# A change to a kernel

A Trainium2 kernel in raw Bass. Each change is traced through the code before it is run; then its result is given, and at the end why.

## The inputs

From the reference program:

~~~python
D_MODEL = 1024
BATCH = 1
SEQ = 1024
DEPTH = 1
DEC_BATCH = 8
DEC_SEQ = 16
PAST_LEN = 1024
CHUNK = 64
N_HEADS = 8
HEAD_DIM = 64
ATTN_W = N_HEADS * HEAD_DIM
N_IDX_HEADS = 8
IDX_DIM = 64
TOPK_MAX = 256
CONV_CH = 512
CONV_K = 31
FFN_HIDDEN = -(-8 * D_MODEL // (3 * 256)) * 256
NUM_BUCKETS = 32
MAX_DISTANCE = 128
Q_BLOCK = 128
EPS = 1e-6
NEG = -1e30
IN_SIZES = (ATTN_W, ATTN_W, ATTN_W, N_IDX_HEADS * IDX_DIM, IDX_DIM, N_IDX_HEADS, 2 * CONV_CH, D_MODEL, D_MODEL)
IN_COLS = 3 * ATTN_W + N_IDX_HEADS * IDX_DIM + IDX_DIM + N_IDX_HEADS + 2 * CONV_CH + 2 * D_MODEL
kernel_name = "hybrid_dsa_conformer_stream_step"
_drawn_inputs = setup_inputs
def setup_inputs(seed: int = 0) -> dict:
    key = jax.random.key(seed)
    ks = jax.random.split(key, 26)
    f32 = jnp.float32
    def nrm(k, shape, scale):
        return jax.random.normal(k, shape, f32) * scale
    def gain(k, shape):
        return 1.0 + 0.05 * jax.random.normal(k, shape, f32)
    return {
        "x_prompt": nrm(ks[0], (BATCH, SEQ, D_MODEL), 1.0),
        "x_sample": nrm(ks[1], (DEC_BATCH, DEC_SEQ, D_MODEL), 1.0),
        "cache_k": nrm(ks[2], (DEPTH, DEC_BATCH, PAST_LEN, N_HEADS, HEAD_DIM), 1.0),
        "cache_v": nrm(ks[3], (DEPTH, DEC_BATCH, PAST_LEN, N_HEADS, HEAD_DIM), 1.0),
        "cache_idx_k": nrm(ks[4], (DEPTH, DEC_BATCH, PAST_LEN, IDX_DIM), 1.0),
        "state_conv": nrm(ks[5], (DEPTH, DEC_BATCH, CONV_K - 1, CONV_CH), 0.5),
        "rel_bias": nrm(ks[6], (NUM_BUCKETS, N_HEADS), 0.5),
        "norm_mix_g": gain(ks[7], (DEPTH, D_MODEL)),
        "w_in": nrm(ks[8], (DEPTH, D_MODEL, IN_COLS), D_MODEL ** -0.5),
        "q_norm_g": gain(ks[9], (DEPTH, HEAD_DIM)),
        "k_norm_g": gain(ks[10], (DEPTH, HEAD_DIM)),
        "idx_k_norm_g": gain(ks[11], (DEPTH, IDX_DIM)),
        "conv_dw_w": nrm(ks[12], (DEPTH, CONV_K, 1, CONV_CH), CONV_K ** -0.5),
        "conv_dw_b": nrm(ks[13], (DEPTH, CONV_CH), 0.02),
        "conv_ln_g": gain(ks[14], (DEPTH, CONV_CH)),
        "conv_ln_b": nrm(ks[15], (DEPTH, CONV_CH), 0.02),
        "w_conv_out": nrm(ks[16], (DEPTH, CONV_CH, D_MODEL), CONV_CH ** -0.5),
        "w_attn_out": nrm(ks[17], (DEPTH, ATTN_W, D_MODEL), ATTN_W ** -0.5),
        "w_out": nrm(ks[18], (DEPTH, D_MODEL, D_MODEL), D_MODEL ** -0.5),
        "norm_ffn_g": gain(ks[19], (DEPTH, D_MODEL)),
        "w_ffn_gate": nrm(ks[20], (DEPTH, D_MODEL, FFN_HIDDEN), D_MODEL ** -0.5),
        "w_ffn_up": nrm(ks[21], (DEPTH, D_MODEL, FFN_HIDDEN), D_MODEL ** -0.5),
        "w_ffn_down": nrm(ks[22], (DEPTH, FFN_HIDDEN, D_MODEL), FFN_HIDDEN ** -0.5),
    }
def setup_inputs(seed=0):
    import zlib
    import numpy as np
    out = dict(_drawn_inputs(seed))
    spreads = {}
    factors = {'q_norm_g': 8.0, 'conv_dw_b': 4.082, 'conv_ln_g': 2.869, 'conv_ln_b': 7.909}
    for name, (base, spread) in spreads.items():
        noise = np.random.default_rng([zlib.crc32(name.encode()), seed]).standard_normal(out[name].shape)
        drawn = base * np.exp(spread * noise) if base else spread * noise
        out[name] = __import__('jax').numpy.asarray(drawn.astype(out[name].dtype))
    for name, factor in factors.items():
        out[name] = (out[name] * factor).astype(out[name].dtype)
    return out
~~~

## The kernel

This version passes the check below. Parts that the changes do not touch are left out, as marked.

~~~python
import math
from contextlib import ExitStack
import numpy as np
import concourse.bass as bass
from concourse import mybir
F32 = mybir.dt.float32
F32R = mybir.dt.float32r
ALU = mybir.AluOpType
ACT = mybir.ActivationFunctionType
AX = mybir.AxisListType
P = 128
D = 1024
NP = 1024
NS, QS = 8, 16
PAST = 1024
NTOK = NP + NS * QS
NT = NTOK // P
PB = NP // P
G = 384
NG = NTOK // G
H, HD = 8, 64
HP = H // 2
AW = H * HD
CH = 512
CT = CH // P
CK = 31
HIST = CK - 1
FF = -(-8 * D // (3 * 256)) * 256
FT = FF // P
KD = D // P
TOPK = 256
CHUNK = 64
NB = 32
EPS = 1e-6
NEG = -1e30
TAKEN = -3e38
LS = PAST + NS * QS
RMIN = -(2 * P - 1)
RN = 3 * P
IDXC = H * HD
ISC = (HD ** -0.5) * (H ** -0.5)
UP = HIST + NP
US = HIST + QS
UW = UP + NS * US
SLAB = 53184
CONVO = 17088
def bucket_rows():
    rel = np.arange(RMIN, RMIN + RN)
    n = np.abs(rel)
    nf = np.maximum(n, 1).astype(np.float32)
    large = 8 + (np.log(nf / np.float32(8)) / np.float32(math.log(16)) * np.float32(8)).astype(np.int32)
    b = np.where(rel > 0, 16, 0) + np.where(n < 8, n, np.minimum(large, 15))
    return (b[None, :] == np.arange(NB)[:, None]).astype(np.float32)
class Chain:
    def __init__(self, eng, sem):
        self.eng, self.sem, self.n, self.base, self.i, self.per = eng, sem, 0, 0, None, 0
    def add(self, ins):
        ins.then_inc(self.sem, 1)
        self.n += 1
    def loop(self, i, per):
        self.base, self.n, self.i, self.per = self.base + self.n, 0, i, per
    def done(self, trips):
        assert self.n == self.per, (self.n, self.per)
        self.base, self.n, self.i = self.base + trips * self.per, 0, None
    def wait(self):
        at = self.base + self.n
        self.eng.wait_ge(self.sem, at if self.i is None else self.i * self.per + at)
    def link(self, ins):
        self.add(ins)
        self.wait()
def build(nc, A, O):
    with ExitStack() as ctx:
        sbuf0 = -(-nc.sbuf_base // 32) * 32
        ps = ctx.enter_context(nc.psum_tensor("ps", [P, 8 * 512], F32))
        def sem(name):
            return ctx.enter_context(nc.semaphore(name))
        at = [0]
        bufs = [0]
        def take(n, off=None):
            if off is None:
                off = at[0]
                at[0] += n
            return place(n, off, F32)
        def take_r(n, off):
            return place(n, off, F32R)
        def place(n, off, dtype):
            assert off + n <= SLAB
            bufs[0] += 1
            return nc.alloc_sbuf_tensor_at(f"buf{bufs[0]}", [P, n], dtype, offset=sbuf0 + 4 * off)[:]
        def bank(b, n=512, w=1):
            return ps[:, 512 * b:512 * (b + w - 1) + n]
        ident = take(P)
        ones = take(P)
        gmix = take(D)
        o_g = at[0]
        qg, kg = take(AW), take(AW)
        ikg = take(HD)
        small = take(400)
        iwN = take(NT * H).rearrange("p (t h) -> p t h", t=NT)
        delta = take(QS)
        newneg = take(P)
        mhalf = small[:, 0:16]
        ss = small[:, 16:32]
        ms = small[:, 32:48]
        rstd = small[:, 48:64]
        iwS = small[:, 64:72]
        cw = small[:, 72:72 + CT * CK].rearrange("p (j k) -> p j k", j=CT)
        cb = small[:, 196:200]
        lng = small[:, 200:204]
        lnb = small[:, 204:208]
        mx = small[:, 208:224]
        nmx = small[:, 224:240]
        sm = small[:, 240:256]
        rc = small[:, 256:272]
        m8 = small[:, 272:280]
        epsc = small[:, 280:281]
        per_d = small[:, 281:282]
# ... lines 118 to 121 left out
        rsq = small[:, 352:384]
        o_h = at[0]
        hT = take(KD * NTOK).rearrange("p (k t) -> p k t", k=KD)
        o_q = at[0]
        qT = take(HP * NTOK).rearrange("p (c t) -> p c t", c=HP)
        o_k = at[0]
        kT = take(HP * NTOK).rearrange("p (c t) -> p c t", c=HP)
        score = {b: take((b + 1) * P) for b in range(2, PB)}
        scoreS = take(LS)
        uT = take(CT * UW).rearrange("p (j t) -> p j t", j=CT)
        o_w = at[0]
        iqT = take(HP * NTOK, o_q).rearrange("p (c t) -> p c t", c=HP)
        wiq = take(KD * IDXC, o_k).rearrange("p (k c) -> p k c", k=KD)
# ... lines 135 to 137 left out
        ikcT = take(4 * PAST, o_w + 8 * PAST).rearrange("p (s t) -> p s t", s=4)
        o += 6 * PAST
        ikT = take(NTOK, o)
        o += NTOK
        rl = take(2 * LS, o_w + CONVO + NTOK).rearrange("p (s t) -> p s t", s=2)
        ikwN = take(NT * 72, o_w + 3 * LS).rearrange("p (t c) -> p t c", t=NT)
        ikn = take(NT * P, o_w + 3 * LS + NT * 72).rearrange("p (t c) -> p t c", t=NT)
        assert 3 * LS + NT * 72 + NT * P <= 6 * D
        iqS = take(H * P, o).rearrange("p (s h q) -> p s h q", s=NS, h=H)
        o += H * P
        wikw = take(KD * 72, o).rearrange("p (k c) -> p k c", k=KD)
        o += KD * 72
        SW = take(NS * P, o).rearrange("p (s t) -> p s t", s=NS)
        o += NS * P
        st = take(2 * CH, o).rearrange("p (s c) -> p s c", s=2)
        o += 2 * CH
        ikwT = take(NTOK, o)
        o += NTOK
        hhi = take_r(KD * NTOK, o_w).rearrange("p (k t) -> p k t", k=KD)
        hlo = take_r(KD * NTOK, o_h).rearrange("p (k t) -> p k t", k=KD)
        wcol = take(4 * KD * P, o_k).rearrange("p (s k c) -> p s k c", s=4, k=KD)
        wcollo = take_r(4 * KD * P, o_k).rearrange("p (s k c) -> p s k c", s=4, k=KD)
        wcolhi = take_r(4 * KD * P, o_q).rearrange("p (s k c) -> p s k c", s=4, k=KD)
        gb = take(2 * NTOK, o_w + KD * NTOK).rearrange("p (s t) -> p s t", s=2)
        wqkv = [take(KD * AW, o_w + KD * NTOK + 2 * NTOK).rearrange("p (k c) -> p k c", k=KD),
                take(KD * AW, o_w).rearrange("p (k c) -> p k c", k=KD)]
        o = o_w + KD * AW
        hs = take(3 * D, o).rearrange("p (s k t) -> p s k t", s=3, k=KD)
        raw = take(3 * AW, o + 3 * D).rearrange("p (s c) -> p s c", s=3)
        qn = take(3 * AW, o + 3 * D + 3 * AW).rearrange("p (s c) -> p s c", s=3)
        sqc = take(CT * NTOK, o_w + KD * D).rearrange("p (j t) -> p j t", j=CT)
        o = o_w + CONVO
        sigb = take(NTOK, o).rearrange("p (c t) -> p c t", c=NG)
        acc = take(NTOK, o)
        acc_pool = take(NTOK, o_w + (KD + 2) * NTOK + KD * AW)
        tap = take(NTOK, o + 2 * NTOK)
        acopy = take(NTOK, o + NTOK).rearrange("p (c t) -> p c t", c=NG)
# ... lines 175 to 179 left out
        NLOG = (PB - 2) * H
# ... lines 181 to 185 left out
        attnT = take(HP * NTOK, o_h + NT * AW).rearrange("p (c t) -> p c t", c=HP)
        lp = take(2 * LS, o_w).rearrange("p (s t) -> p s t", s=2)
        pT = take(2 * LS, o_w + 2 * LS).rearrange("p (s t) -> p s t", s=2)
        biasS = take(LS, o_w + 4 * LS)
        o = o_w + 5 * LS
        kcT = [take(HP * PAST, b).rearrange("p (c t) -> p c t", c=HP) for b in (o, o + 16 * AW)]
        vc = [take(8 * AW, b).rearrange("p (k c) -> p k c", k=8) for b in (o + 8 * AW, o_h)]
        o += 24 * AW
        lpP = [lp[:, 0], lp[:, 1], take(NP, o_g)]
        assert NP <= 2 * AW
        near = take(H * 2 * P, o + 2 * H * QS).rearrange("p (h j) -> p h j", h=H)
        maskS = take(2 * LS, o).rearrange("p (s t) -> p s t", s=2)
        nb = [gmix[:, 2 * P * e:2 * P * (e + 1)] for e in range(2)]
        mask0 = gmix[:, 4 * P:6 * P]
        o_s = o_k + HP * NTOK
        qbd = take(NS * HP * P, o_s).rearrange("p (s c m) -> p s c m", s=NS, c=HP)
        mergedT = take(KD * NTOK, o_q).rearrange("p (k t) -> p k t", k=KD)
        o = o_w + 5 * LS
        wab = take(2 * KD * P, o).rearrange("p (s k c) -> p s k c", s=2, k=KD)
        gt = take(4 * NTOK, o + 2 * KD * P).rearrange("p (s g t) -> p s g t", s=2, g=2)
        part = take(2 * 2 * G, o_w + LS + 2 * KD * P).rearrange("p (s g t) -> p s g t", s=2, g=2)
        attnhi = take_r(HP * NTOK, o_h).rearrange("p (c t) -> p c t", c=HP)
        attnlo = take_r(HP * NTOK, o_h + NT * AW).rearrange("p (c t) -> p c t", c=HP)
        chi = take_r(CT * NTOK, o_s).rearrange("p (j t) -> p j t", j=CT)
        clo = take_r(CT * UW, o_w - CT * UW).rearrange("p (j t) -> p j t", j=CT)[:, :, 0:NTOK]
        wabhi = take_r(2 * KD * P, o_w + LS).rearrange("p (s k c) -> p s k c", s=2, k=KD)
        wablo = take_r(2 * KD * P, o_w + 5 * LS).rearrange("p (s k c) -> p s k c", s=2, k=KD)
        wout = take(KD * D, o + 2 * KD * P + 4 * NTOK).rearrange("p (k c) -> p k c", k=KD)
        hs2 = take(3 * D, o_w - 3 * D).rearrange("p (s k t) -> p s k t", s=3, k=KD)
        xs = take(3 * D, o_w + KD * NTOK).rearrange("p (s d) -> p s d", s=3)
        x1 = take(NT * D, o_h).rearrange("p (t d) -> p t d", t=NT)
        h2hi = take_r(KD * NTOK, o_w).rearrange("p (k t) -> p k t", k=KD)
        h2lo = take_r(KD * NTOK, o_q).rearrange("p (k t) -> p k t", k=KD)
        o = o_s
        wraw = take(2 * 2 * D, o).rearrange("p (s n) -> p s n", s=2)
        wguhi = take_r(2 * 2 * D, o + 4 * D).rearrange("p (s n) -> p s n", s=2)
        sg = take(2 * G, o + 8 * D).rearrange("p (s t) -> p s t", s=2)
        fhi = take_r(2 * G, o + 8 * D + 2 * G).rearrange("p (s t) -> p s t", s=2)
        flo = take_r(2 * G, o + 8 * D + 4 * G).rearrange("p (s t) -> p s t", s=2)
        assert o + 8 * D + 6 * G <= o_w
        o = o_w + KD * NTOK
        ys = take(3 * D, o).rearrange("p (s d) -> p s d", s=3)
        wgulo = take_r(2 * 2 * D, o + 3 * D).rearrange("p (s n) -> p s n", s=2)
        wdraw = take(2 * D, o + 7 * D).rearrange("p (s n) -> p s n", s=2)
        wdlo = take_r(2 * D, o + 7 * D).rearrange("p (s n) -> p s n", s=2)
        wdhi = take_r(2 * D, o + 9 * D).rearrange("p (s n) -> p s n", s=2)
        units = [(b, h) for b in range(PB) for h in range(H)]
        s = {}
        def S(name):
            if name not in s:
                s[name] = sem(name)
            return s[name]
        block = ctx.enter_context(nc.Block())
        def tok(t, n=P):
            return bass.ds(t * n, n)
        NCONST = 15
        NGLU, NCOL = 2 * CT, 2 * CT + 2 * KD
        POOL_TAPS = CK // 2
        EARLY = 1
        LN_END = EARLY + 1 + 3 * 2 * NG + 1
        NEARLY = 6
        assert NEARLY < H and NEARLY * HP * P <= (PB - 3) * (PB + 4) // 2 * P
        def ln_step(n):
            first = EARLY + 1
            return {first + 3 * (2 * c + k): (k, c) for c in range(NG) for k in range(2)}.get(n)
        @block.sync
        def _(sp):
            def const(dst, src):
                sp.dma_start(dst, src).then_inc(S("const_in"), 16)
# ... lines 255 to 299 left out
            def col_in(i, m):
                sp.dma_start(wcol[:, m], A["w_cols"][bass.ds(i * 4 + m, 1)].rearrange("o p k c -> p (o k) c"))\
                    .then_inc(S(f"wcol_in{m}"), 16)
# ... lines 303 to 322 left out
            def copy_h(c, i, first):
                for j in range(3):
                    if not first:
                        sp.wait_ge(S("qkv_done"), c * NT + i * 3 + j - 2)
                    sp.dma_start(hs[:, j], A["hT_scr"][bass.ds(i * 3 + j, 1)]
                                 .rearrange("o p (k t) -> p (o k) t", k=KD)).then_inc(S(f"hs_in{j}"), 16)
# ... lines 329 to 338 left out
            def skewed(h):
                flat = A["bias_scr"].rearrange("h q r -> (h q r)")
                at0 = h * P * RN + P - 1
                return flat[at0:at0 + P * (RN - 1)].rearrange("(q r) -> q r", r=RN - 1)
            sp.wait_ge(S("mask_made"), PB - 1)
            sp.dma_start(A["mask_scr"], scoreS).then_inc(S("mask_out"), 16)
            sp.wait_ge(S("bias_out"), 16)
            sp.wait_ge(S("conv_pool_made"), 1)
# ... lines 347 to 359 left out
            def stream_in(st_):
                if st_ >= 2:
                    sp.wait_ge(S("qk_done"), len(units) + st_ - 1)
                sp.dma_start(kcT[st_ % 2], A["cache_k"][st_]).then_inc(S(f"kc_in{st_ % 2}"), 16)
            def values_in(st_):
                if st_ >= 2:
                    sp.wait_ge(S("pvS_done"), st_ - 1)
                sp.dma_start(vc[st_ % 2], A["cache_v"][st_].rearrange("(k p) c -> p k c", p=P))\
                    .then_inc(S(f"vc_in{st_ % 2}"), 16)
            def mask_in(st_):
                if st_ >= 2:
                    sp.wait_ge(S("biased"), len(units) + st_ - 1)
                sp.dma_start(maskS[:, st_ % 2], A["mask_scr"][st_ * QS:(st_ + 1) * QS].unsqueeze(0)
                             .to_broadcast([H, QS, LS])).then_inc(S(f"maskS_in{st_ % 2}"), 16)
            stream_in(0)
            values_in(0)
# ... lines 376 to 387 left out
            def merge_in(i, e):
                ct = i * 2 + e
                sp.dma_start(wab[:, e], A["w_ab"][bass.ds(ct, 1)].rearrange("o p k c -> p (o k) c"))\
                    .then_inc(S(f"wab_in{e}"), 16)
                for g in range(2):
                    sp.dma_start(gt[:, e, g], A["gate_scr"][bass.ds(ct + g * KD, 1)].rearrange("o p t -> p (o t)"))\
                        .then_inc(S(f"gt_in{e}{g}"), 16)
# ... lines 395 to 406 left out
            def w_tile(ct):
                return A["w_ffn"][bass.ds(ct, 1)].rearrange("o p n -> p (o n)")
            def gu_in(ct, e):
                sp.dma_start(wraw[:, e], w_tile(ct)[:, 0:2 * D]).then_inc(S(f"wgu_in{e}"), 16)
            def merged_in(i, j):
                sp.dma_start(hs2[:, j], mergedT[:, :, tok(i * 3 + j)]).then_inc(S(f"hs2_in{j}"), 16)
# ... lines 413 to 425 left out
            def pair_in(g, i, first=False):
                for e in range(2):
                    u = g * FT + i * 2 + e
                    if not (first and e == 0):
                        sp.wait_ge(S("wgu_split"), u)
                    gu_in(i * 2 + e + 1, 1 - e)
                    if not first:
                        sp.wait_ge(S("down_done"), u - 1)
                    sp.dma_start(wdraw[:, e], w_tile(i * 2 + e)[:, 2 * D:3 * D]).then_inc(S(f"wd_in{e}"), 16)
            def y_out(g):
                for tt in range(3):
                    sp.wait_ge(S("y_made"), g * 6 + tt * 2 + 2)
                    sp.dma_start(O["y"][tok(g * 3 + tt), :], ys[:, tt]).then_inc(S(f"y_out{tt}"), 16)
# ... lines 439 to 455 left out
        def _(pe):
            mm = nc.tensor.matmul
            def mm3(dst, whi, wlo, xhi, xlo, start, stop):
                mm(dst, whi, xhi, start=start, stop=False)
                mm(dst, whi, xlo, start=False, stop=False)
                return mm(dst, wlo, xhi, start=False, stop=stop)
# ... lines 462 to 507 left out
            for b in range(2, PB):
                L = (b + 1) * P
# ... lines 510 to 522 left out
            def sum_heads(st_):
                pe.wait_ge(S("relu_done"), n + st_ + 1)
                for o0, w in ((0, 512), (512, 512), (1024, 128)):
                    l = mm(bank(5, w=3)[:, o0:o0 + w], SW[:, st_], rl[:, st_ % 2, o0:o0 + w],
                           start=st_ == 0, stop=st_ == NS - 1)
                l.then_inc(S("heads_summed"), 1)
# ... lines 529 to 541 left out
            def columns(i, m, first=False):
                t = i * 4 + m
                pe.wait_ge(S("col_split"), t + 1)
                for c in range(NG):
                    if first and m < 2:
                        pe.wait_ge(S("h_split"), c + 1)
                    else:
                        pe.wait_ge(S("col_evac"), (t - 2) * NG + c + 1)
                    for k in range(KD):
                        l = mm3(bank(3 * (1 - m % 2) + c, G), wcolhi[:, m, k], wcollo[:, m, k],
                                hhi[:, k, tok(c, G)], hlo[:, k, tok(c, G)], k == 0, k == KD - 1)
                    l.then_inc(S("col_done"), 1)
# ... lines 554 to 568 left out
            def turn(c, t, j, first):
                pe.wait_ge(S("qn_made"), c * NT + t + 1)
                if not first:
                    pe.wait_ge(S("turn_made"), c * NT + t - 2)
                for p in range(HP):
                    l = nc.tensor.transpose(bank(3 + j)[:, p * P:(p + 1) * P], qn[:, j, p * P:(p + 1) * P], ident)
                l.then_inc(S("qk_turned"), 1)
# ... lines 576 to 615 left out
            N = len(units)
            def rows(h):
                return slice(64 * (h % 2), 64 * (h % 2) + 64)
            def logits(n):
                b, h = units[n]
                L = (b + 1) * P
                if n >= 2:
                    pe.wait_ge(S("biased"), n - 1)
                for o0 in range(0, L, 512):
                    w = min(512, L - o0)
                    l = mm(bank(2 * (n % 2), w=2)[:, o0:o0 + w], qT[rows(h), h // 2, tok(b)],
                           kT[rows(h), h // 2, o0:o0 + w])
                l.then_inc(S("qk_done"), 1)
            def turn_p(n):
                pe.wait_ge(S("p_made"), n + 1)
                if n:
                    pe.wait_ge(S("pT_made"), n)
                for k in range(units[n][0] + 1):
                    l = nc.tensor.transpose(bank(4, w=2)[:, tok(k)], lpP[n % 3][:, tok(k)], ident)
                l.then_inc(S("p_turned"), 1)
            def weighted(n):
                b, h = units[n]
                pe.wait_ge(S("pT_made"), n + 1)
                if h % 2 == 0 and n >= 4:
                    pe.wait_ge(S("attn_made"), n // 2 - 1)
                for k in range(b + 1):
                    l = mm(bank(6 + (n // 2) % 2)[rows(h), 0:P], vN[:, k, h * HD:(h + 1) * HD],
                           pT[:, n % 2, tok(k)], start=k == 0, stop=k == b)
                l.then_inc(S("pv_done"), 1)
            def logits_s(st_):
                pe.wait_ge(S(f"kc_in{st_ % 2}"), 16 * (st_ // 2 + 1))
                pe.wait_ge(S("qbd_made"), 4 * (st_ + 1))
                pe.wait_ge(S("biased"), N)
                if st_ >= 1:
                    pe.wait_ge(S("biased"), N + st_)
                for o0, w in ((0, 512), (512, 512), (PAST, P)):
                    dst = bank(1, w=3)[:, o0:o0 + w]
                    for c in range(HP):
                        keys = kcT[st_ % 2][:, c, o0:o0 + w] if o0 < PAST else kT[:, c, NP:NTOK]
                        l = mm(dst, qbd[:, st_, c], keys, start=c == 0, stop=c == HP - 1)
                l.then_inc(S("qk_done"), 1)
# ... lines 657 to 670 left out
            def turn_ps(st_):
                pe.wait_ge(S("p_made"), N + st_ + 1)
                pe.wait_ge(S("pT_made"), N + st_)
                if st_ == 0:
                    pe.wait_ge(S("attn_made"), N // 2)
                for k in range(9):
                    dst = bank(4, w=2)[:, tok(k)] if k < 8 else bank(6, P)
                    l = nc.tensor.transpose(dst, lp[:, (st_ + 1) % 2, tok(k)], ident)
                l.then_inc(S("p_turned"), 1)
            def weighted_s(st_):
                pe.wait_ge(S("pT_made"), N + st_ + 1)
                pe.wait_ge(S(f"vc_in{st_ % 2}"), 16 * (st_ // 2 + 1))
                pe.wait_ge(S("attn_made"), N // 2 + 5 * st_)
                for c in range(HP):
                    for k in range(9):
                        v = vc[st_ % 2][:, k] if k < 8 else vN[:, NT - 1]
                        l = mm(bank(7)[:, c * P:(c + 1) * P], v[:, c * P:(c + 1) * P], pT[:, st_ % 2, tok(k)],
                               start=k == 0, stop=k == 8)
                l.then_inc(S("pvS_done"), 1)
# ... lines 690 to 713 left out
            def turn_h2(t, j, first):
                pe.wait_ge(S("h2_made"), t + 1)
                if not first:
                    pe.wait_ge(S("h2T_split"), t * 2)
                for k in range(KD):
                    l = nc.tensor.transpose(bank(6, w=2)[:, tok(k)], xs[:, j, k * P:(k + 1) * P], ident)
                l.then_inc(S("h2_turned"), 1)
# ... lines 721 to 740 left out
            def gate_up(g, ct, e):
                pe.wait_ge(S("wgu_split"), g * FT + ct + 1)
                for f, made, done in ((0, "silu_made", "g_done"), (1, "f_made", "u_done")):
                    if not (isinstance(ct, int) and ct == 0):
                        pe.wait_ge(S(made), g * FT + ct)
                    for k in range(KD):
                        c = slice((8 * f + k) * P, (8 * f + k + 1) * P)
                        l = mm3(bank(6 + f, G), wguhi[:, e, c], wgulo[:, e, c], h2hi[:, k, tok(g, G)],
                                h2lo[:, k, tok(g, G)], k == 0, k == KD - 1)
                    l.then_inc(S(done), 1)
            def down(g, ct, e, first=False, last=False):
                pe.wait_ge(S("wd_split"), g * FT + ct + 1)
                pe.wait_ge(S("f_split"), g * FT + ct + 1)
                if first and not (isinstance(g, int) and g == 0):
                    pe.wait_ge(S("y_made"), g * 6)
                for tt in range(3):
                    for f in range(2):
                        c = slice(512 * f, 512 * f + 512)
                        l = mm3(bank(2 * tt + f), fhi[:, e, tok(tt)], flo[:, e, tok(tt)], wdhi[:, e, c], wdlo[:, e, c],
                                first, last)
                l.then_inc(S("down_done"), 1)
# ... lines 762 to 783 left out
        def _(act):
            ac = nc.scalar.activation
            def x_squares(i, first=False):
                for j in range(3):
                    act.wait_ge(S(f"x_in{j}"), i * 16 + 16)
                    if not first:
                        act.wait_ge(S("h_turned"), i * 3 + j - 2)
                    ac(hb[:, j], xb[:, j], ACT.Square, accum_out=ss[:, j:j + 1]).then_inc(S("ss_made"), 1)
            def norm_group(i, last=False):
                for j in range(3):
# ... lines 794 to 837 left out
            def col_high(i, m):
                act.wait_ge(S(f"wcol_in{m}"), i * 16 + 16)
                ac(wcolhi[:, m], wcol[:, m], ACT.Copy).then_inc(S("col_high"), 1)
# ... lines 841 to 852 left out
            act.wait_ge(S("heads_summed"), NS)
            ac(scoreS, bank(5, w=3, n=P), ACT.Copy).then_inc(S("scoreS_copied"), 1)
            def columns(i, m, glu):
                t = i * 4 + m
# ... lines 857 to 887 left out
            def turned(c, t, j):
                act.wait_ge(S("qk_turned"), c * NT + t + 1)
                if c == 0:
                    act.dma_start(O["k"][tok(t), :], qn[:, j]).then_inc(S(f"k_out{j}"), 16)
                ac((kT if c == 0 else qT)[:, :, tok(t)], bank(3 + j).rearrange("p (c t) -> p c t", c=HP), ACT.Copy)\
                    .then_inc(S("turn_made"), 1)
# ... lines 894 to 924 left out
            def layer_norm(k, c):
                if k == 0:
                    act.wait_ge(S("d_made"), CT * (c + 1))
                    ac(sqc[:, :, tok(c, G)], cT[:, :, tok(c, G)], ACT.Square).then_inc(S("sq_made"), 1)
                else:
                    act.wait_ge(S("sqsum_done"), c + 1)
                    ac(acc[:, tok(c, G)], bank(3, G), ACT.Copy).then_inc(S("std_made"), 1)
                    if c == NG - 1:
                        act.wait_ge(S("std_made"), NG)
                        ac(acc, acc, ACT.Sqrt, scale=1.0 / CH, bias=epsc).then_inc(S("std_made"), 1)
            def swish():
                act.wait_ge(S("dn_made"), CT)
                for j in range(CT):
                    ac(cT[:, j], cT[:, j], ACT.Silu, scale=lng[:, j:j + 1], bias=lnb[:, j:j + 1])\
                        .then_inc(S("c_made"), 1)
            N = len(units)
            def exps(n, dst, e):
                act.wait_ge(S("nmx_made"), n + 1)
                ac(dst, dst, ACT.Exp, bias=nmx[:, e:e + 1], accum_out=sm[:, e:e + 1]).then_inc(S("exp_done"), 1)
            for n in range(N + 3):
                if ln_step(n - 1):
# ... lines 946 to 950 left out
                if 2 <= n <= N + 1:
                    m = n - 2
                    L = (units[m][0] + 1) * P
# ... lines 954 to 969 left out
            def wab_high(i, e, first=False):
                act.wait_ge(S(f"wab_in{e}"), i * 16 + 16)
                if not first:
                    act.wait_ge(S("ab_done"), (i * 2 + e - 1) * NG)
                ac(wabhi[:, e], wab[:, e], ACT.Copy).then_inc(S("merge_high"), 1)
# ... lines 975 to 986 left out
            def turned_h2(t):
                act.wait_ge(S("h2_turned"), t + 1)
                for f in range(2):
                    ac(h2hi[:, 4 * f:4 * f + 4, tok(t)], bank(6 + f).rearrange("p (k t) -> p k t", k=4), ACT.Copy)\
                        .then_inc(S("h2T_made"), 1)
            def squares(i, first):
                for j in range(3):
                    t = i * 3 + j
                    if not (first and j == 0):
                        turned_h2(t - 1)
                    act.wait_ge(S("x1_made"), (t + 1) * 2)
                    ac(xs[:, j], x1[:, bass.ds(t, 1)].rearrange("p o d -> p (o d)"), ACT.Square,
                       accum_out=ss[:, j:j + 1]).then_inc(S("ss_made"), 1)
            def gu_high(m, e):
                act.wait_ge(S(f"wgu_in{e}"), m * 16)
                ac(wguhi[:, e], wraw[:, e], ACT.Copy).then_inc(S("wgu_high"), 1)
# ... lines 1003 to 1029 left out
        def _(dve):
            ve = nc.vector
            def low(lo, x, hi):
                return ve.tensor_tensor(lo, x, hi.bitcast(F32), ALU.subtract)
# ... lines 1034 to 1038 left out
            def norm_group(i):
                for j in range(3):
                    dve.wait_ge(S("rstd_made"), i * 3 + j + 1)
                    ve.scalar_tensor_tensor(hb[:, j], xb[:, j], rstd[:, j:j + 1], gmix, ALU.mult, ALU.mult)\
                        .then_inc(S("h_made"), 1)
            norm_group(0)
            dve.wait_ge(S("bias_done"), 1)
            ch.link(ve.tensor_copy(bfar[0:H], bank(7, 1)[0:H]))
            ve.tensor_scalar(brow[0:H], bank(7, RN)[0:H], bfar[0:H], None, ALU.subtract).then_inc(S("brow_made"), 1)
            with dve.Fori(1, NG) as i:
                norm_group(i)
            dve.wait_ge(S("ikwN_made"), 2)
            ve.tensor_scalar(iwN, ikwN[:, :, HD:72], ISC, None, ALU.mult).then_inc(S("iw_made"), 1)
            ch.link(ve.tensor_tensor(ikn[:, :, 0:HD], ikwN[:, :, 0:HD], ikwN[:, :, 0:HD], ALU.mult))
            ve.tensor_reduce(ssq[:, 0:NT], ikn[:, :, 0:HD], AX.X, ALU.add).then_inc(S("ssik_made"), 1)
            dve.wait_ge(S("rik_made"), 1)
            ch.link(ve.tensor_tensor(ikwN[:, :, 0:HD], ikwN[:, :, 0:HD],
                                     rsq[:, 0:NT].unsqueeze(2).to_broadcast([P, NT, HD]), ALU.mult))
            for c in range(2):
                ve.tensor_tensor(ikn[:, :, 64 * c:64 * c + 64], ikwN[:, :, 0:HD],
                                 ikg.unsqueeze(1).to_broadcast([P, NT, HD]), ALU.mult).then_inc(S("ikn_made"), 1)
            dve.wait_ge(S("iws_in"), 16 * H)
            ch.wait()
            for st_ in range(NS):
                ve.tensor_scalar(SW[:, st_, st_ * QS:(st_ + 1) * QS], delta, iwS[:, st_:st_ + 1], None, ALU.mult)\
                    .then_inc(S("sw_made"), 1)
            ve.memset(m8, 0.0).then_inc(S("sw_made"), 1)
            dve.wait_ge(S("sw_made"), NS + 1)
            for b, sc in [(b, score[b]) for b in range(2, PB)] + [(PB, scoreS)]:
                dve.wait_ge(S("score_done"), b - 1)
                for _ in range(TOPK // 8):
                    ch.link(ve.max(m8, sc))
                    ch.link(ve.match_replace(sc, m8, sc, TAKEN))
                ve.tensor_scalar(sc, sc, TAKEN, NEG, ALU.is_gt, ALU.mult).then_inc(S("mask_made"), 1)
            dve.wait_ge(S("u_turned"), 1)
            dve.wait_ge(S("u_made"), 2 * CT)
            def conv_tap(j, d):
                outs = (acc[:, 0:NP], acc[:, NP:NTOK].rearrange("p (s q) -> p s q", s=NS))
                w = cw[:, j, d:d + 1]
                for x, out in ((uT[:, j, d:d + NP], outs[0]), (uSamp[:, j, :, d:d + QS], outs[1])):
                    if d == 0:
                        ch.add(ve.tensor_scalar(out, x, w, cb[:, j:j + 1], ALU.mult, ALU.add))
                    elif (j, d) == (CT - 1, POOL_TAPS):
                        ch.add(ve.tensor_scalar(out, x, w, None, ALU.mult))
                    else:
                        ch.add(ve.scalar_tensor_tensor(out, x, w, out, ALU.mult, ALU.add))
                ch.wait()
                if (j, d) == (CT - 1, CK - 1):
                    dve.wait_ge(S("conv_pool_made"), 1)
                    ve.tensor_tensor(cT[:, j], acc, acc_pool, ALU.add).then_inc(S("conv_made"), 1)
                    dve.wait_ge(S("conv_made"), j + 1)
                elif d == CK - 1:
                    ve.tensor_copy(cT[:, j], acc).then_inc(S("conv_made"), 1)
                    dve.wait_ge(S("conv_made"), j + 1)
# ... lines 1093 to 1096 left out
            def less_mean(c):
                dve.wait_ge(S("csum_done"), c + 1)
                for j in range(CT):
                    ve.scalar_tensor_tensor(cT[:, j, tok(c, G)], bank(1, G), -1.0 / CH, cT[:, j, tok(c, G)],
                                            ALU.mult, ALU.add).then_inc(S("d_made"), 1)
            def over_std(j):
                dve.wait_ge(S("std_made"), NG + 1)
                if j < NG:
                    ch.link(ve.reciprocal(acc[:, tok(j, G)], acc[:, tok(j, G)]))
                else:
                    ve.tensor_tensor(cT[:, j - NG], cT[:, j - NG], acc, ALU.mult).then_inc(S("dn_made"), 1)
            dve.wait_ge(S("qkv_done"), 3 * NT)
            ve.memset(biasS, 0.0).then_inc(S("biasS_zero"), 1)
            N = len(units)
            def normalize(n, p, e):
                dve.wait_ge(S("exp_done"), n + 1)
                ch.link(ve.reciprocal(rc[:, e:e + 1], sm[:, e:e + 1]))
                ve.tensor_scalar(p, p, rc[:, e:e + 1], None, ALU.mult).then_inc(S("p_made"), 1)
            def bias_max(dst, src, add, e, start):
                return ve.tensor_tensor_reduce(dst, src, add, 1.0, start, ALU.add, ALU.max, mx[:, e:e + 1])
            def negate(n, e):
                dve.wait_ge(S("biased"), n + 1)
                ve.tensor_scalar(nmx[:, e:e + 1], mx[:, e:e + 1], -1.0, None, ALU.mult)\
                    .then_inc(S("nmx_made"), 1)
            def diagonal(st_):
                ch.link(ve.memset(qbd[:, st_], 0.0))
                for par in range(2):
                    r = slice(64 * par, 64 * par + 64)
                    t = slice(NP + st_ * QS, NP + (st_ + 1) * QS)
                    d = qbd[r, st_].rearrange("p c m -> p (c m)")
                    ve.tensor_copy(d[:, QS * par:QS * par + 480].rearrange("p (c x) -> p c x", x=160)[:, :, 0:QS],
                                   qT[r, 0:3, t]).then_inc(S("qbd_made"), 1)
                    ve.tensor_copy(d[:, 480 + QS * par:496 + QS * par], qT[r, 3, t]).then_inc(S("qbd_made"), 1)
            for n in range(N + 1):
                if N - NEARLY <= n < N:
                    diagonal(n - (N - NEARLY))
                if n < N:
                    b, h = units[n]
                    e, L = n % 3, (b + 1) * P
                    far = max(L - 2 * P, 0)
                    src = bank(2 * (n % 2), w=2)
                    dve.wait_ge(S("qk_done"), n + 1)
                    if n >= 3:
                        dve.wait_ge(S("p_turned"), n - 2)
                        dve.wait_ge(S("nmx_made"), n - 2)
                    start = -3e38
                    if far:
                        ch.link(bias_max(lpP[e][:, 0:far], src[:, 0:far], score[b][:, 0:far], 3 + e, -3e38))
                        start = mx[:, 3 + e:4 + e]
                    dve.wait_ge(S("nb_made"), n + 1)
# ... lines 1147 to 1161 left out
            def outputs(st_):
                dve.wait_ge(S("pvS_done"), st_ + 1)
                for par in range(2):
                    r = slice(64 * par, 64 * par + 64)
                    t = slice(NP + st_ * QS, NP + (st_ + 1) * QS)
                    o = bank(7)[r, QS * par:QS * par + 480].rearrange("p (c x) -> p c x", x=160)
                    ve.tensor_copy(attnT[r, 0:3, t], o[:, :, 0:QS]).then_inc(S("attn_made"), 1)
                    ve.tensor_copy(attnT[r, 3, t], bank(7)[r, 480 + QS * par:496 + QS * par])\
                        .then_inc(S("attn_made"), 1)
                ve.memset(m8, 0.0).then_inc(S("attn_made"), 1)
            def wab_low(m, e, first=False):
                dve.wait_ge(S("merge_high"), NG + 1 if first else m + 1 + 2 * NG)
                low(wablo[:, e], wab[:, e], wabhi[:, e]).then_inc(S("merge_split"), 1)
            def conv_low():
                for c in range(NG):
                    dve.wait_ge(S("merge_high"), c + 1)
                    low(clo[:, :, tok(c, G)], cT[:, :, tok(c, G)], chi[:, :, tok(c, G)]).then_inc(S("merge_split"), 1)
                wab_low(0, 0, True)
# ... lines 1180 to 1221 left out
            def normed(t, j):
                dve.wait_ge(S("rstd_made"), NT + t + 1)
                ve.scalar_tensor_tensor(xs[:, j], x1[:, bass.ds(t, 1)].rearrange("p o d -> p (o d)"),
                                        rstd[:, j:j + 1], gmix, ALU.mult, ALU.mult).then_inc(S("h2_made"), 1)
            def h2_low(t):
                dve.wait_ge(S("h2T_made"), t * 2 + 2)
                for f in range(2):
                    low(h2lo[:, 4 * f:4 * f + 4, tok(t)], bank(6 + f).rearrange("p (k t) -> p k t", k=4),
                        h2hi[:, 4 * f:4 * f + 4, tok(t)]).then_inc(S("h2T_split"), 1)
            def gu_low(m, e):
                dve.wait_ge(S("wgu_high"), m)
                low(wgulo[:, e], wraw[:, e], wguhi[:, e]).then_inc(S("wgu_split"), 1)
# ... lines 1234 to 1251 left out
            def hidden_tile(g, i, e, first=False):
                u = g * FT + i * 2 + e
                gu_low(u + 2, 1 - e)
                dve.wait_ge(S("u_done"), u + 1)
                dve.wait_ge(S("silu_made"), u + 1)
                ve.tensor_tensor(sg[:, e], sg[:, e], bank(7, G), ALU.mult).then_inc(S("f_made"), 1)
                dve.wait_ge(S("f_high"), u + 1)
                low(flo[:, e], sg[:, e], fhi[:, e]).then_inc(S("f_split"), 1)
                if first:
                    h2_low(NT - 1)
                dve.wait_ge(S("wd_high"), u + 1)
                low(wdlo[:, e], wdraw[:, e], wdhi[:, e]).then_inc(S("wd_split"), 1)
# ... lines 1264 to 1282 left out
        def _(pool):
# ... lines 1284 to 1289 left out
            ch.add(gp.memset(per_hd, 1.0 / HD))
            ch.wait()
            def norm_group(i):
                for j in range(3):
                    pool.wait_ge(S("ss_made"), i * 3 + j + 1)
                    ch.link(gp.tensor_tensor(ms[:, j:j + 1], ss[:, j:j + 1], per_d, ALU.mult))
                    ch.link(gp.tensor_tensor(ms[:, j:j + 1], ms[:, j:j + 1], epsc, ALU.add))
                    gp.tensor_tensor(rstd[:, j:j + 1], ms[:, j:j + 1], mhalf[:, 0:1], ALU.pow)\
                        .then_inc(S("rstd_made"), 1)
# ... lines 1299 to 1309 left out
            for b in range(2, PB):
                L = (b + 1) * P
                for h in range(H):
# ... lines 1313 to 1315 left out
                    else:
                        pool.wait_ge(S("term_added"), n)
                        l = gp.tensor_tensor(score[b], rl[:, n % 2, 0:L], score[b], ALU.add)
                    l.then_inc(S("term_added"), 1)
                    n += 1
                pool.wait_ge(S("term_added"), n)
                gp.memset(score[b][0:CHUNK, L - CHUNK:L], NEG).then_inc(S("score_done"), 1)
            def low(lo, x, hi):
                return gp.tensor_tensor(lo, x, hi.bitcast(F32), ALU.subtract)
            def col_low(t):
                pool.wait_ge(S("col_high"), t + 1)
                low(wcollo[:, t % 4], wcol[:, t % 4], wcolhi[:, t % 4]).then_inc(S("col_split"), 1)
# ... lines 1328 to 1333 left out
            pool.wait_ge(S("scoreS_copied"), 1)
            gp.tensor_tensor(scoreS[:, PAST:LS], scoreS[:, PAST:LS], newneg, ALU.add).then_inc(S("score_done"), 1)
            def conv_tap(j, d):
                w = cw[:, j, d:d + 1]
                if d == 0:
                    outs = (acc_pool[:, 0:NP], acc_pool[:, NP:NTOK].rearrange("p (s q) -> p s q", s=NS))
                else:
                    outs = (tap[:, 0:NP], tap[:, NP:NTOK].rearrange("p (s q) -> p s q", s=NS))
                ch.wait()
                for x, out in ((uT[:, j, d:d + NP], outs[0]), (uSamp[:, j, :, d:d + QS], outs[1])):
                    if d == 0:
                        ch.add(gp.tensor_scalar(out, x, w, cb[:, j:j + 1], ALU.mult, ALU.add))
                    else:
                        ch.add(gp.tensor_scalar(out, x, w, None, ALU.mult))
                if d:
                    ch.wait()
                    l = gp.tensor_tensor(acc_pool, tap, acc_pool, ALU.add)
                    if d == POOL_TAPS - 1:
                        l.then_inc(S("conv_pool_made"), 1)
                    else:
                        ch.add(l)
            pool.wait_ge(S("state_made"), 2)
            taps = 0
            for t in range(NCOL - 3):
                col_low(t + 3)
                if t < NGLU and t % 2:
                    j = t // 2
                    pool.wait_ge(S("col_evac"), NG * (t + 1))
                    a, b = (v.rearrange("p c t -> p (c t)") for v in (acopy, sigb))
                    gp.tensor_tensor(uT[:, j, HIST:UP], a[:, 0:NP], b[:, 0:NP], ALU.mult).then_inc(S("u_made"), 1)
                    gp.tensor_tensor(uSamp[:, j, :, HIST:US], a[:, NP:NTOK].rearrange("p (s q) -> p s q", s=NS),
                                     b[:, NP:NTOK].rearrange("p (s q) -> p s q", s=NS), ALU.mult)\
                        .then_inc(S("u_made"), 1)
                if t == NGLU - 1:
# ... lines 1368 to 1379 left out
            def qk_norm(c, i, first):
                for j in range(3):
                    n = c * NT + i * 3 + j
                    pool.wait_ge(S("qkv_evac"), n + 1)
                    if c < 2:
                        q3 = raw[:, j].rearrange("p (h d) -> p h d", h=H)
                        r = slice(j * H, (j + 1) * H)
                        ch.link(gp.tensor_tensor(msq[:, r], ssq[:, r], per_hd, ALU.mult))
                        ch.link(gp.tensor_tensor(msq[:, r], msq[:, r], eps8, ALU.add))
                        ch.link(gp.tensor_tensor(rsq[:, r], msq[:, r], mhalf[:, 0:H], ALU.pow))
                        ch.link(gp.tensor_tensor(q3, q3, rsq[:, r].unsqueeze(2).to_broadcast([P, H, HD]), ALU.mult))
                        if not (c == 0 and first):
                            pool.wait_ge(S("qk_turned"), n - 2)
                            if c == 0:
                                pool.wait_ge(S(f"k_out{j}"), i * 16)
                            else:
                                pool.wait_ge(S(f"k_out{j}"), NG * 16)
                        gp.tensor_tensor(qn[:, j], raw[:, j], kg if c == 0 else qg, ALU.mult).then_inc(S("qn_made"), 1)
            for c in range(2):
                qk_norm(c, 0, True)
                with pool.Fori(1, NG) as i:
                    ch.loop(i - 1, 12)
                    qk_norm(c, i, False)
                ch.done(NG - 1)
            while taps < POOL_TAPS:
                conv_tap(CT - 1, taps)
                taps += 1
            ch.link(gp.memset(mask0, 0.0))
            ch.link(gp.memset(mask0[0:CHUNK, 2 * P - CHUNK:2 * P], NEG))
            pool.wait_ge(S("near_in"), 16 * H)
            for n, (b, h) in enumerate(units):
                if n >= 2:
                    pool.wait_ge(S("biased"), n - 1)
                if b >= 2:
                    pool.wait_ge(S("mask_made"), b - 1)
                m = mask0 if b < 2 else score[b][:, (b - 1) * P:(b + 1) * P]
                gp.tensor_tensor(nb[n % 2], m, near[:, h], ALU.add).then_inc(S("nb_made"), 1)
            pool.wait_ge(S("biasS_in"), 16 * 2 * H)
            for st_ in range(NS):
                pool.wait_ge(S(f"maskS_in{st_ % 2}"), 16 * (st_ // 2 + 1))
                gp.tensor_tensor(maskS[:, st_ % 2], maskS[:, st_ % 2], biasS, ALU.add).then_inc(S("maskS_made"), 1)
            def norm2_group(i):
                for j in range(3):
                    pool.wait_ge(S("ss_made"), NT + i * 3 + j + 1)
                    ch.link(gp.tensor_tensor(ms[:, j:j + 1], ss[:, j:j + 1], per_d, ALU.mult))
                    ch.link(gp.tensor_tensor(ms[:, j:j + 1], ms[:, j:j + 1], epsc, ALU.add))
                    gp.tensor_tensor(rstd[:, j:j + 1], ms[:, j:j + 1], mhalf[:, 0:1], ALU.pow)\
                        .then_inc(S("rstd_made"), 1)
# ... lines 1428 to 1431 left out
def layouts(i):
# ... lines 1433 to 1440 left out
    out = {
        "x": cat(i["x_prompt"][0], i["x_sample"].reshape(-1, D)),
        "ident": np.eye(P, dtype=np.float32),
        "delta": con(np.tile(np.eye(QS, dtype=np.float32), (H, 1))),
        "newneg": np.where(np.kron(np.eye(NS), np.ones((QS, QS))) > 0, 0.0, NEG).astype(np.float32),
        "onehot": bucket_rows(),
        "rel_bias": con(i["rel_bias"]),
# ... lines 1448 to 1450 left out
        "qg": con(np.tile(i["q_norm_g"][0], H)),
        "kg": con(np.tile(i["k_norm_g"][0], H)),
# ... lines 1453 to 1471 left out
SCRATCH = {"hT_scr": (NT, P, KD * P), "iw_scr": (P, H), "gate_scr": (2 * KD, P, NTOK), "bias_scr": (H, P, RN), "mask_scr": (P, LS)}
OUTS = {"y": (NTOK, D), "k": (NTOK, AW), "v": (NTOK, AW), "ik": (NTOK, HD),
        "conv_prompt": (HIST, CH), "conv_sample": (NS * HIST, CH)}
def kernel(**inputs):
# ... lines 1476 to 1479 left out
    A = {k[3:]: nc.dram_tensor(k, v.shape, mybir.dt.from_np(v.dtype), kind="ExternalInput").ap()
         for k, v in arrays.items()}
    A.update({k: nc.dram_tensor(k, sh, F32, kind="Internal").ap() for k, sh in SCRATCH.items()})
    O = {k: nc.dram_tensor(f"out_{k}", sh, F32, kind="ExternalOutput").ap() for k, sh in OUTS.items()}
# ... lines 1484 to 1492 left out
~~~

## The check

Each version is built for the chip and then run in the instruction-level simulator with its race detector on. The run must end, and the outputs must be finite and agree with the reference within bounds. A version can fail by a data race, a semaphore race, a deadlock, NaN or inf, wrong values, a read of memory that it has not written, or a refusal by the build. The simulator fills memory that was never written with NaN and refuses most reads of bytes that still belong to an earlier tile.

## Change 1, to the kernel above

~~~diff
--- before.py
+++ after.py
@@ -5,6 +5,9 @@
 from concourse import mybir
 F32 = mybir.dt.float32
 F32R = mybir.dt.float32r
+I32 = mybir.dt.int32
+U16 = mybir.dt.uint16
+U8 = mybir.dt.uint8
 ALU = mybir.AluOpType
 ACT = mybir.ActivationFunctionType
 AX = mybir.AxisListType
@@ -33,7 +36,6 @@
 NB = 32
 EPS = 1e-6
 NEG = -1e30
-TAKEN = -3e38
 LS = PAST + NS * QS
 RMIN = -(2 * P - 1)
 RN = 3 * P
@@ -41,6 +43,7 @@
 ISC = (HD ** -0.5) * (H ** -0.5)
 UP = HIST + NP
 US = HIST + QS
+NSEL = PB - 1
 UW = UP + NS * US
 SLAB = 53184
 CONVO = 17088
@@ -91,6 +94,7 @@
             return ps[:, 512 * b:512 * (b + w - 1) + n]
         ident = take(P)
         ones = take(P)
+        o_gmix = at[0]
         gmix = take(D)
         o_g = at[0]
         qg, kg = take(AW), take(AW)
@@ -153,6 +157,15 @@
         o += 2 * CH
         ikwT = take(NTOK, o)
         o += NTOK
+        hit = place(LS, o_gmix, U8)
+        upto = place(LS, o_gmix + LS // 4, U16)
+        o = o_gmix + 3 * LS // 4
+        thr = place(NSEL, o, I32)
+        flip = place(NSEL, o + 8, I32)
+        cnt = take(NSEL, o + 16)
+        rest = take(NSEL, o + 24)
+        assert NSEL <= 8 and o + 32 <= o_gmix + D
+        thrf = thr.bitcast(F32)
         hhi = take_r(KD * NTOK, o_w).rearrange("p (k t) -> p k t", k=KD)
         hlo = take_r(KD * NTOK, o_h).rearrange("p (k t) -> p k t", k=KD)
         wcol = take(4 * KD * P, o_k).rearrange("p (s k c) -> p s k c", s=4, k=KD)
@@ -229,6 +242,7 @@
         wdraw = take(2 * D, o + 7 * D).rearrange("p (s n) -> p s n", s=2)
         wdlo = take_r(2 * D, o + 7 * D).rearrange("p (s n) -> p s n", s=2)
         wdhi = take_r(2 * D, o + 9 * D).rearrange("p (s n) -> p s n", s=2)
+        select = [(score[b], (b + 1) * P) for b in range(2, PB)] + [(scoreS, LS)]
         units = [(b, h) for b in range(PB) for h in range(H)]
         s = {}
         def S(name):
@@ -1064,12 +1078,30 @@
                     .then_inc(S("sw_made"), 1)
             ve.memset(m8, 0.0).then_inc(S("sw_made"), 1)
             dve.wait_ge(S("sw_made"), NS + 1)
-            for b, sc in [(b, score[b]) for b in range(2, PB)] + [(PB, scoreS)]:
-                dve.wait_ge(S("score_done"), b - 1)
-                for _ in range(TOPK // 8):
-                    ch.link(ve.max(m8, sc))
-                    ch.link(ve.match_replace(sc, m8, sc, TAKEN))
-                ve.tensor_scalar(sc, sc, TAKEN, NEG, ALU.is_gt, ALU.mult).then_inc(S("mask_made"), 1)
+            def count(op):
+                for n, (sc, L) in enumerate(select):
+                    ch.add(ve.tensor_scalar(hit[:, 0:L], sc, thrf[:, n:n + 1], None, op, ALU.add,
+                                            accum_out=cnt[:, n:n + 1]))
+                ch.wait()
+            dve.wait_ge(S("score_done"), NSEL)
+            ch.link(ve.memset(thr, 0))
+            for bit in range(31, -1, -1):
+                count(ALU.is_ge)
+                ch.link(ve.tensor_scalar(flip, cnt, float(TOPK), -1.0 if bit == 31 else float(1 << bit),
+                                         ALU.is_lt, ALU.mult))
+                if bit:
+                    ch.link(ve.scalar_tensor_tensor(thr, thr, 1 << (bit - 1), flip, ALU.bitwise_xor, ALU.bitwise_xor))
+                else:
+                    ch.link(ve.tensor_tensor(thr, thr, flip, ALU.bitwise_xor))
+            count(ALU.is_gt)
+            ch.link(ve.tensor_scalar(rest, cnt, -1.0, float(TOPK), ALU.mult, ALU.add))
+            for n, (sc, L) in enumerate(select):
+                ch.link(ve.tensor_scalar(hit[:, 0:L], sc, thrf[:, n:n + 1], None, ALU.is_equal))
+                ch.link(ve.tensor_tensor_scan(upto[:, 0:L], hit[:, 0:L], hit[:, 0:L], 0.0, ALU.add, ALU.max))
+                ch.link(ve.scalar_tensor_tensor(hit[:, 0:L], upto[:, 0:L], rest[:, n:n + 1], hit[:, 0:L],
+                                                ALU.is_gt, ALU.mult))
+                ch.link(ve.tensor_scalar(sc, sc, thrf[:, n:n + 1], NEG, ALU.is_lt, ALU.mult))
+                ve.scalar_tensor_tensor(sc, hit[:, 0:L], NEG, sc, ALU.mult, ALU.add).then_inc(S("mask_made"), 1)
             dve.wait_ge(S("u_turned"), 1)
             dve.wait_ge(S("u_made"), 2 * CT)
             def conv_tap(j, d):
@@ -1404,6 +1436,7 @@
             while taps < POOL_TAPS:
                 conv_tap(CT - 1, taps)
                 taps += 1
+            pool.wait_ge(S("mask_made"), NSEL)
             ch.link(gp.memset(mask0, 0.0))
             ch.link(gp.memset(mask0[0:CHUNK, 2 * P - CHUNK:2 * P], NEG))
             pool.wait_ge(S("near_in"), 16 * H)
~~~

### Trace

1. The diff, hunk by hunk.
   - Names `I32`, `U16`, `U8` are added. `TAKEN` is removed. `NSEL = PB - 1` = 7 is added.
   - `o_gmix = at[0]` is recorded before `gmix`.
   - New views inside gmix: `hit` (u8), `upto` (u16), `thr`, `flip` (i32), `cnt`, `rest` (f32), and `thrf`, the float view of `thr`.
   - `select` lists six `score[b]` and `scoreS`.
   - The DVE max/match_replace loop becomes a 32-step bit search plus tie handling. It touches `score_done`, `mask_made` and the DVE chain.
   - Pool gains `wait_ge(S("mask_made"), NSEL)` before the `mask0` memsets.

2. Layout in words from `o_gmix`. `hit` has 1152 bytes, so 0..287. `upto` has 2304 bytes, so 288..863. Then `thr` 864..870, `flip` 872..878, `cnt` 880..886, `rest` 888..894. The assert needs 864+32 = 896 <= 1024, and it holds. `place` checks `off + n` in elements, which over-counts narrow types harmlessly. `upto` starts at an even byte and the i32 views at multiples of 4. No view overlaps another, and none reaches `qg` at `o_g`.

3. Does the new use destroy a live gmix? Its early DVE readers are the `scalar_tensor_tensor(hb..., gmix, ...)` of `norm_group`, all issued before the select. `ikwN_made` >= 2 is waited on in between. The index projection that it reports consumes transposed h from all nine tiles, though parts of that path are left out. The late reader `normed` needs other gains, because `nb` and `mask0` already overwrite gmix in the base. No early read is lost.

4. Could Pool write over the search state? `nb[0]`, `nb[1]` cover words 0..511 and `mask0` 512..767. These overlap `hit` and `upto`. In the base the b < 2 units did not wait on `mask_made`, but now `pool.wait_ge(S("mask_made"), NSEL)` precedes `ch.link(gp.memset(mask0, 0.0))` and every `nb` write. The seventh increment sits on the last DVE instruction that reads `hit`. Earlier `upto` uses were linked. This crossing is ordered.

5. Does that wait, or the collected `dve.wait_ge(S("score_done"), NSEL)`, close a cycle? Pool raises `score_done` for b = 2..7 (six), then once after `scoreS_copied`: seven, all before its new wait. ScalarE's copy waits only on `heads_summed`. `mask_made` still gets 7 increments, so SP's `PB - 1` is met. Pool finishes its taps and raises `conv_pool_made` before the new wait, so DVE's conv is not starved. No printed producer of a score waits on a mask. No cycle appears.

6. The search, positive case. `thr` = 0 and bit 31 counts values >= 0.0. With cnt >= 256, `flip` = 0 and `thr` = 0 ^ 2^30 = 0x40000000 (2.0). At bit 30, a count below 256 gives `flip` = 2^30, which clears it, and 2^29 is set. A middle trip, bit 15, may clear 2^15 and sets 2^14. The last, bit 0, takes the plain xor. The result is the greatest pattern with count >= 256, that is, the 256th largest value.

7. Negative case. `flip` = -1, so `thr` = 0x40000000 ^ 0xFFFFFFFF = 0xBFFFFFFF, just above -2.0. Later xors set and clear bits of the complemented key, for which greater key means greater float. Could a NaN pattern be tested? That needs the high key bits all rejected, but every row has finite scores or -1e30 and L >= 384, so the count reaches 256 first. The -0.0 pattern compares like 0.0 and fails as that did.

8. Number formats. `flip` is a power of two or -1, exact in fp32 and in i32. The Trainium skill says that in bit-vector mode xor and an immediate work on raw 32-bit patterns, so `1 << (bit - 1)` is right if encoded as an integer. The builder's encoding is not printed. `cnt` is fp32 and at most 1152. The u8 `hit` holds 0 or 1, and `accum_out` goes to fp32 `cnt`, so it is not narrowed. `thrf` is a [P,1] fp32 pointer. All operands are in SBUF, on the same start partition.

9. Ties. `rest` = 256 - count(>). The scan gives max(state + hit, hit), a running count up to 1152, exact in u16. `hit` becomes (upto > rest) * hit, the ties beyond quota. Suppose 250 above and 10 equal: rest = 6, ties 7..10 are marked. `sc` becomes NEG below the threshold and 0 elsewhere, then the marked ties receive NEG. Earliest ties are kept, as repeated match_replace does. The two NEG conditions exclude each other, so none is doubled. NEG keys lie below the threshold: the first 64 rows at b = 2 have 320 open keys.

10. Read-after-write on DVE. `count` adds seven increments and waits before `flip` reads `cnt`. `flip` and `thr` are linked, and so are `rest`, `hit`, `upto`, the second `hit` and the first `sc`. The last `sc` write is not linked, but its later readers on Pool and SP wait on `mask_made`, DVE's own read in `bias_max` comes after later `dve_chain` waits, and the next n uses another score. Every DVE dependency of this kind has its wait.

11. Does anything order the repeated writes of `hit`? In `count`, seven instructions write `hit[:, 0:L]` with no wait between them. At tile n+1 the `is_equal` write follows the unlinked read `ve.scalar_tensor_tensor(sc, hit...)` of tile n. These are write-after-write and write-after-read pairs on one engine. The Trainium skill describes the VectorE queue as strict FIFO, with the next op not starting until the pipe empties, and its measured staleness is for reads after writes. The values written in `count` are never read. `hit` in the tie loop is written after the final `count` wait. Data stays right.

12. Would the race detector object to step 11? The base waits in comparable places: `sw_made` NS+1 before `m8` is rewritten, `conv_made` before `acc` is rewritten, `nmx_made` before `mx` is reused. That pattern leaves a real doubt. No printed line shows one-engine pairs of this kind being refused, and no page states it. The doubt stays open as the main risk.

13. Leftovers. `m8` keeps its memset and later memsets. No printed use of `TAKEN` remains. Chain counts on DVE are static outside loops, so `wait` targets track the additions; the search sits outside any `Fori`. Every search name is written before it is read: `thr` by memset, `cnt` by `count`, `flip` by its compare.

14. Weighing. Arithmetic, layout, cross-engine order and progress all close. The riskiest new access is Pool's write of `mask0` and `nb` over `hit` and `upto`, closed by `pool.wait_ge(S("mask_made"), NSEL)`. The remaining danger is a data race reported on the shared `hit`, followed by the encoding of the integer immediate. The forecast is a pass, with a data race as the alternative.

Verdict before the run: it passes the check (chance of passing: 60 in 100).

### Result

The version failed with a data race.

~~~text
RaceCondition: Single-core race (core 0)
WRITE(buf36_84) without proper synchronization with prior op WRITE(buf36_84) which is DVE instruction #31, but this WRITE is only synchronized with DVE instructions through #30.
Prior Instruction I-7421 : DVE TensorScalarPtr wait:S[dve_chain]>=5 out=[dt.uint8@buf36_84_set:[[1152, 128], [1, 384]], dt.float32@buf40_88_set:[[7, 128], [1, 1]]] in=[dt.float32@buf14_62_set:[[384, 128], [1, 384]], dt.float32@buf38_86_set:[[7, 128], [1, 1]]] op0=AluOpType.is_ge reverse0=False op1=AluOpType.add reverse1=False apply_transpose=False is_tensor_scalar_addr=False is_scalar_tensor_tensor=False is_tensor_tensor_scan=False negate_second_output=False  update:S[dve_chain]++1
Current Instruction I-7422 : DVE TensorScalarPtr out=[dt.uint8@buf36_84_set:[[1152, 128], [1, 512]], dt.float32@buf40_88_set+1:[[7, 128], [1, 1]]] in=[dt.float32@buf15_63_set:[[512, 128], [1, 512]], dt.float32@buf38_86_set+1:[[7, 128], [1, 1]]] op0=AluOpType.is_ge reverse0=False op1=AluOpType.add reverse1=False apply_transpose=False is_tensor_scalar_addr=False is_scalar_tensor_tensor=False is_tensor_tensor_scan=False negate_second_output=False  update:S[dve_chain]++1
~~~

## Trying a fix

Steps 11 and 12 found it: in `count`, I-7422 rewrites `hit` (`buf36_84`) while synchronized only through DVE #30, not I-7421, #31. A repair that keeps the one shared `hit` must put a wait or an explicit drain after each counting instruction, and another, as on `mask_made`, before the next tie tile rewrites the `hit` just read.

~~~diff
--- before.py
+++ after.py
@@ -1081,7 +1081,6 @@
             def count(op):
                 for n, (sc, L) in enumerate(select):
-                    ch.add(ve.tensor_scalar(hit[:, 0:L], sc, thrf[:, n:n + 1], None, op, ALU.add,
-                                            accum_out=cnt[:, n:n + 1]))
-                ch.wait()
+                    ch.link(ve.tensor_scalar(hit[:, 0:L], sc, thrf[:, n:n + 1], None, op, ALU.add,
+                                             accum_out=cnt[:, n:n + 1]))
             dve.wait_ge(S("score_done"), NSEL)
             ch.link(ve.memset(thr, 0))
@@ -1103,4 +1102,5 @@
                 ch.link(ve.tensor_scalar(sc, sc, thrf[:, n:n + 1], NEG, ALU.is_lt, ALU.mult))
                 ve.scalar_tensor_tensor(sc, hit[:, 0:L], NEG, sc, ALU.mult, ALU.add).then_inc(S("mask_made"), 1)
+                dve.wait_ge(S("mask_made"), n + 1)
             dve.wait_ge(S("u_turned"), 1)
             dve.wait_ge(S("u_made"), 2 * CT)
~~~

Each `ch.link` waits for the counting write before the next one, and the last also covers all seven `cnt` columns. The added `mask_made` wait counts increments that DVE has already issued, so it cannot deadlock, and it closes the reuse of `hit` between tie tiles. No buffer or increment count changes. What remains is a fault hidden by the early stop, above all the encoding of the integer xor immediate or the narrow outputs. Chance of passing: 82 in 100.

The patched version passed the check.

The run confirms that the patched version passes, though it was not run on a chip. The patch cures the fault: each write of `hit` in `count` now completes before the next is issued. It puts a wait after each of the seven counting instructions; before, only the last had one. The `mask_made` wait in the tie loop was not tested alone, so the run does not prove it needed, and the word "must" in the try goes too far for it.

## Why change 1 failed

The rule comes from the message: two overlapping writes on VectorE need a completion wait or an explicit drain between them, and queue order is not enough. `ch.add` increments `dve_chain` without waiting, and the single `ch.wait()` came after all seven writes. Before the change, every `max` and `match_replace` of the selection loop went through `ch.link`, so each rewrite of `m8` followed a wait.

On a chip this pair should do no harm, by the code: the `hit` values in `count` are never read, the `cnt` columns differ, and `is_equal` rewrites `hit` after a wait. This was not run. The Trainium skill's VectorE page says that its DRAIN is not a data-visibility fence and that an op that is not held starts earlier, so FIFO order alone would not protect live bytes.

The trace in hindsight. The forecast was wrong. Step 11 found the exact pair and closed it on FIFO order and an emptying pipe. It left out the warning that an op that is not held starts earlier. That the values are dead answers what the chip computes, but not whether the detector sees an ordering.

Step 12 kept the doubt open but weighed it too lightly. The kernel shows the convention: `conv_tap` waits with `ch.wait()` after each tap's pair of writes, `dve.wait_ge(S("conv_made"), j + 1)` stands before `acc` is overwritten, and `dve.wait_ge(S("nmx_made"), n - 2)` guards reuse of `mx`. Each is a wait by DVE on its own increments. Step 14 then called Pool's write of `mask0` and `nb` the riskiest new access, while the run stopped at DVE's rewrite of `hit`.

Step 11 also named a second place: the `is_equal` write to `hit` after the unlinked last read of the previous tile. The patched version orders it with `dve.wait_ge(S("mask_made"), n + 1)` at the end of each tile. The failing run stopped earlier, so no run shows whether the checker would report it, though it is likely by the same rule.

To carry over. When a change makes several raw VectorE instructions share a throwaway output, check for a completion wait between each two writes of the same bytes; dead values and one in-order queue do not satisfy this race detector.
